# A change to a kernel

A Trainium2 kernel in raw Bass. Each change is traced through the code before it is run; then its result is given, and at the end why.

## The inputs

From the reference program:

~~~python
D_MODEL = 1024
BATCH = 1
SEQ = 512
DEPTH = 1
N_MIXERS = 2
N_HYENA_LAYERS = (DEPTH + N_MIXERS - 1) // N_MIXERS
N_NA_LAYERS = DEPTH // N_MIXERS
GRID_W = 64
RMS_EPS = 1e-6
HY_SHORT_CONV = 3
HY_EMB_DIM = 33
HY_N_BANDS = (HY_EMB_DIM - 1) // 2
HY_FILTER_WIDTH = 64
HY_FAST_DECAY_PCT = 0.3
HY_SLOW_DECAY_PCT = 1.5
HY_DECAY_TARGET = 1e-2
NA_HEADS = 16
NA_HEAD_DIM = D_MODEL // NA_HEADS
NA_KH = 8
NA_KW = 16
FFN_HIDDEN = -(-8 * D_MODEL // (3 * 256)) * 256
DEPTH_2 = 2
CHUNK = 64
N_MEM = 256
A_GROUPS = 4
A_GROUP_DIM = 128
A_WIDTH = A_GROUPS * A_GROUP_DIM
A_BLOCK = 128
FOX_HEADS = 8
FOX_HEAD_DIM = 64
FOX_WIDTH = FOX_HEADS * FOX_HEAD_DIM
Q_BLOCK = 128
POOL_WINDOWS = (2, 4, 8, 16)
POOL_GROUP_DIM = 128
POOL_WIDTH = len(POOL_WINDOWS) * POOL_GROUP_DIM
CONV_WIDTH = 512
CONV_K = 3
MIX_WIDTH = 1024
EVEN_IN = 2 * A_WIDTH + 3 * FOX_WIDTH + FOX_HEADS
ODD_IN = POOL_WIDTH + 3 * CONV_WIDTH
XA_HEADS = 4
XA_HEAD_DIM = 128
XA_WIDTH = XA_HEADS * XA_HEAD_DIM
def setup_inputs(seed=0):
    out = dict(first_inputs(seed))
    for name, value in second_inputs(seed + 1).items():
        if name != "x":
            out[name + "_2"] = value
    return out
def setup_inputs(seed=0):
    import zlib
    import numpy as np
    out = dict(_drawn_inputs(seed))
    spreads = {}
    factors = {'norm_ffn': 2.74,
     'hy_f_b1': 8.0,
     'hy_f_b2': 8.0,
     'hy_f_b3': 8.0,
     'hy_f_freq': 8.0,
     'g_xa_2': 8.0,
     'g_mem_2': 5.503,
     'xa_gq_2': 8.0,
     'xa_gk_2': 8.0,
     'e_g_qn_2': 6.017,
     'e_g_kn_2': 5.236,
     'o_s_pool_2': 2.932}
    for name, (base, spread) in spreads.items():
        noise = np.random.default_rng([zlib.crc32(name.encode()), seed]).standard_normal(out[name].shape)
        drawn = base * np.exp(spread * noise) if base else spread * noise
        out[name] = __import__('jax').numpy.asarray(drawn.astype(out[name].dtype))
    for name, factor in factors.items():
        out[name] = (out[name] * factor).astype(out[name].dtype)
    return out
~~~

## The kernel

This version passes the check below. Parts that the changes do not touch are left out, as marked.

~~~python
import math
from contextlib import ExitStack, contextmanager
import numpy as np
import concourse.bass as bass
from concourse import mybir
P = 128
T = 512
D = 1024
KT = D // P
TT = T // P
FF = -(-(8 * D) // (3 * 256)) * 256
FT = FF // P
M = 256
BLK = 2048
HALF_BLK = BLK // 2
BLK_HALVES = (slice(0, HALF_BLK), slice(HALF_BLK, BLK))
EPS = 1e-6
NEG = -1e30
HEADS, HD = 8, 64
XH, XD = 4, 128
CH = 64
MIXED_AT = 58 * 1024
# ... lines 23 to 31 left out
def param_columns():
    col, at = {}, 0
    for name, n in PARAM_A + PARAM_B:
        col[name] = at
        at += n
    for name in PARAM_64:
        col[name] = at
# ... lines 39 to 70 stand in the diff
    feat = np.concatenate([t[None, :], np.cos(arg), -np.sin(arg)]).astype(f32)[:, even_odd]
    n = even_odd.astype(f64)
    ang = math.pi * ((n[:, None] * (2.0 * np.arange(256) + 1.0)[None, :]) % (2 * NF)) / NF
    fwd = np.stack([np.cos(ang), -np.sin(ang)], 1).reshape(TT, P, 512).transpose(1, 0, 2).reshape(P, BLK)
    inv = np.stack([np.cos(ang.T), -np.sin(ang.T)]) * (2.0 / NF)
# ... lines 76 to 92 stand in the diff
        for j in range(2):
            if h + 1 < XH:
                order.append(("S", h + 1, j))
# ... lines 96 to 100 left out
class Count:
    def __init__(self, sem, step=1):
        self.sem, self.step, self.n, self.i, self.per = sem, step, 0, None, 0
    def value(self, back=0):
        v = self.step * (self.n - back)
        return v if self.i is None else self.i * (self.step * self.per) + v
    def next(self, k=1):
        self.n += k
        return self.value()
@contextmanager
def counted_loop(eng, trips, counts):
    start = {c: c.n for c in counts}
    with eng.Fori(0, trips) as i:
        for c, per in counts.items():
            c.i, c.per = i, per
        yield i
    for c, per in counts.items():
        assert c.n - start[c] == per, (c.sem, c.n - start[c], per)
        c.i, c.n = None, c.n + per * (trips - 1)
def build(nc, ins, out):
# ... lines 121 to 123 left out
    AX = mybir.AxisListType
# ... lines 125 to 127 left out
    def at(name, shape, dtype=F32, offset=None):
        size = 4 * int(np.prod(shape[1:]))
        if offset is None:
            offset = base[0]
            base[0] = -(-(offset + size) // 32) * 32
        assert offset + size <= END, name
        return nc.alloc_sbuf_tensor_at(name, list(shape), dtype, offset=offset)
# ... lines 135 to 139 left out
    small = at("small", [P, 136])
# ... lines 141 to 146 left out
    a_at = base[0]
    a_hi = at("a_hi", [P, KT, T], F32R)
    a_lo = at("a_lo", [P, KT, T], F32R)
    tmp_at = base[0]
    tmp = [at(f"tmp{i}", [P, T]) for i in range(5)]
    rstd = at("rstd", [P, T])
    sumsq_at = base[0]
# ... lines 154 to 161 stand in the diff
    def par(name, k=0, rows=P):
        return param[0:rows, COL[name] + k:COL[name] + k + 1]
    ident = c("ident", P)
    def area(start=None):
        pos = [region if start is None else start]
        def put(name, shape, dtype=F32):
            t = at(name, shape, dtype, offset=pos[0])
            pos[0] += -(-4 * int(np.prod(shape[1:])) // 32) * 32
            return t
        return put, pos
    put, _ = area()
# ... lines 173 to 175 left out
    put, pos = area()
# ... lines 177 to 194 left out
    late_h, _ = area(h3_at)
# ... lines 196 to 203 left out
    net, _ = area(net_at)
# ... lines 205 to 213 left out
    for half, start in enumerate((a_at, eo_at)):
        y_lo_at = start + 8 * 4 * HALF
        y_hi.append(at(f"y_hi{half}", [P, 8, HALF], F32R, offset=start))
        y_lo.append(at(f"y_lo{half}", [P, 8, HALF], F32R, offset=y_lo_at))
        y_raw.append(at(f"y_raw{half}", [P, 8, HALF], offset=y_lo_at))
    put, _ = area()
# ... lines 220 to 248 stand in the diff
    m_hi = put("m_hi", [P, KT, M], F32R)
    m_lo = put("m_lo", [P, KT, M], F32R)
    k_tok = put("k_tok", [P, 2, T])
# ... lines 252 to 263 left out
    late_x, _ = area(mem_at)
    xo_hi = late_x("xo_hi", [P, XH, T], F32R)
    xo_lo = late_x("xo_lo", [P, XH, T], F32R)
    put, _ = area()
# ... lines 268 to 272 left out
    put, _ = area(region + MIXED_AT)
    yo_hi = put("yo_hi", [P, KT, T], F32R)
    yo_lo = put("yo_lo", [P, KT, T], F32R)
    put, _ = area()
    o_tok = put("o_tok", [P, TT, D])
    acc = ctx.enter_context(nc.psum_tensor("acc", [P, 4, 512], F32))
    aux = ctx.enter_context(nc.psum_tensor("aux", [P, 4, 512], F32))
    def sem(name):
        return ctx.enter_context(nc.semaphore(name))
    raw_ready = [sem(f"raw_ready{s}") for s in range(2)]
    raw_clear = sem("raw_clear")
    w_hi_ready = sem("w_hi_ready")
    w_lo_ready = sem("w_lo_ready")
    w_passed = sem("w_passed")
    acc_ready = sem("acc_ready")
    acc_free = sem("acc_free")
    aux_ready = sem("aux_ready")
    aux_free = sem("aux_free")
    act_input = sem("act_input")
    act_result = sem("act_result")
    act_step = sem("act_step")
    sine_ready = sem("sine_ready")
    tap_abs = sem("tap_abs")
    tap_sum = sem("tap_sum")
    eo_hi_ready = sem("eo_hi_ready")
    eo_ready = sem("eo_ready")
    y_hi_ready = sem("y_hi_ready")
    y_lo_ready = sem("y_lo_ready")
    pool_step = sem("pool_step")
    sq_ready = sem("sq_ready")
    pe_input = sem("pe_input")
    dve_step = sem("dve_step")
    out_done = sem("out_done")
    in_x = [sem(f"in_x{j}") for j in range(4)]
    in_ident, in_const, in_filter = sem("in_ident"), sem("in_const"), sem("in_filter")
# ... lines 308 to 314 stand in the diff
    assert DOWN[-1][1] == FT
    n_blocks = [0]
    block_outs = []
    mark, acc_mark = {}, {}
    def small_inputs(eng):
        r = 8
        for name, n in PARAM_A[1:] + PARAM_B:
# ... lines 322 to 324 left out
            dst, r0 = (row_a, r) if r < P else (row_b, r - P)
            eng.dma_start(dst[r0:r0 + n, :], a.rearrange("(r c) -> r c", c=P)).then_inc(in_param, 16)
# ... lines 327 to 332 left out
        for dst, name in ((fw1, "hy_f_w1"), (fw2, "hy_f_w2"), (fw3, "hy_f_w3")):
            eng.dma_start(dst[:, :], ins[name][0]).then_inc(in_filter, 16)
        eng.dma_start(feat[:, :], ins["const_feat"]).then_inc(in_filter, 16)
        eng.dma_start(ca[:, P:NCA], ins["const_a"][:, P:NCA]).then_inc(in_const, 16)
# ... lines 337 to 345 left out
    def _(pe):
        lo_seen, acc_freed, aux_freed = Count(w_lo_ready), Count(acc_free), Count(aux_free)
        inputs, squares = Count(pe_input), Count(sq_ready)
        n_acc, n_aux, scores = [0], [0], [0]
        def block_done(outs):
            block_outs.append(outs + scores[0] if outs else 0)
            if outs:
                scores[0] = 0
        def open_acc(name=None):
            acc_mark[name] = n_acc[0]
            if n_acc[0] >= 4:
                pe.wait_ge(acc_free, acc_freed.next())
            n_acc[0] += 1
            return acc[:, (n_acc[0] - 1) % 4, :]
        def open_aux(name=None):
            if n_aux[0] >= 4:
                pe.wait_ge(aux_free, aux_freed.next())
            mark[name] = n_aux[0]
            n_aux[0] += 1
            return aux[:, (n_aux[0] - 1) % 4, :]
        def aux_result(name):
            pe.wait_ge(aux_free, mark[name] + 1)
        def operand(k=1):
            pe.wait_ge(pe_input, inputs.next(k))
        def second_half():
            pe.wait_ge(w_lo_ready, lo_seen.next())
        def block_in(k, width, whole=False):
            pe.wait_ge(w_lo_ready, lo_seen.next(2 if whole else 1))
            s = len(block_outs) % 2
            return [w[s][:, 0:k * width].rearrange("p (k c) -> p k c", k=k) for w in (w_hi, w_lo)]
        def exact(o, l_hi, l_lo, r_hi, r_lo, start, stop):
            nc.tensor.matmul(o, l_hi, r_hi, start=start, stop=False)
            nc.tensor.matmul(o, l_hi, r_lo, start=False, stop=False)
            return nc.tensor.matmul(o, l_lo, r_hi, start=False, stop=stop)
        def acc_result(name):
            pe.wait_ge(acc_free, acc_mark[name] + 1)
        def wide_block(r_hi, r_lo, kt=KT, outs=2, between=None, wait_from=KT, n=T, rows=P, name=None,
                       inside=None):
            wh, wl = block_in(kt, rows * outs, whole=kt * rows * outs <= HALF_BLK)
            for o in range(outs):
                bank = open_acc((name, o))
                for k in range(kt):
                    if k >= wait_from and o == 0:
                        operand()
                    if inside and o == 1 and k == kt // 2:
                        inside()
                    if o == 0 and k * rows * outs == HALF_BLK:
                        second_half()
                    cs = slice(o * rows, (o + 1) * rows)
                    last = exact(bank[0:rows, 0:n], wh[:, k, cs], wl[:, k, cs], r_hi[:, k, 0:n], r_lo[:, k, 0:n],
                                 k == 0, k == kt - 1)
                last.then_inc(acc_ready, 1)
                if between and o == 0:
                    between()
            block_done(outs)
        def token_blocks(l_hi, l_lo, tiles, name=None, between=None):
            banks = []
            for b in range(2):
                wh, wl = block_in(4, 512)
                for t in range(tiles):
# ... lines 406 to 413 left out
                    if b == 1:
                        last.then_inc(acc_ready, 1)
# ... lines 416 to 420 left out
        def stats(sums=sumsq, wait=True):
            if wait:
                pe.wait_ge(acc_free, n_acc[0] - 2)
            bank = open_aux("stats")
            nc.tensor.matmul(bank, ones[:, :], sums[:, :], start=True, stop=True).then_inc(aux_ready, 1)
        def stats_columns(*sums):
            bank = open_aux("stats_columns")
            for j, s in enumerate(sums):
# ... lines 429 to 435 stand in the diff
                n = part.shape[0]
                last = nc.tensor.transpose(bank[:, j * P:j * P + n], part, ident[0:n, 0:n])
            last.then_inc(aux_ready, 1)
        def plain(name, l, r, rows=P, n=T):
            bank = open_aux(name)
            nc.tensor.matmul(bank[0:rows, 0:n], l, r, start=True, stop=True).then_inc(aux_ready, 1)
        def out_projection(r_hi, r_lo, ready=0, after_first=None):
            for j in range(4):
                wide_block(r_hi, r_lo, wait_from=ready if j == 0 else KT)
# ... lines 445 to 547 left out
        def swiglu():
            wide_block(a_hi, a_lo, inside=stats, wait_from=0)
# ... lines 550 to 556 left out
            for pair in range(4):
                banks = []
                for k0, k1 in DOWN:
                    wh, wl = block_in(k1 - k0, 256)
                    for o in range(2):
                        if k0 == 0:
                            banks.append(open_acc())
                        cs = slice(o * P, (o + 1) * P)
# ... lines 565 to 572 left out
                        if k1 == FT:
                            last.then_inc(acc_ready, 1)
                    if k1 != FT:
                        last.then_inc(w_passed, 1)
                    block_done(2 if k1 == FT else 0)
        swiglu()
        def even_stats():
# ... lines 580 to 585 stand in the diff
                last = nc.tensor.matmul(bank[:, t * P:(t + 1) * P], g_tok[:, t, g * P:(g + 1) * P], w_sp[:, g, :],
                                        start=True, stop=True)
            last.then_inc(aux_ready, 1)
        wide_block(a_hi, a_lo, inside=even_stats, wait_from=0)
        wide_block(a_hi, a_lo)
# ... lines 591 to 637 stand in the diff
                for m in range(2):
                    acc_result((("key", layer), m))
                    transposes(("key", layer, m), [k_tok[:, m, h * P:(h + 1) * P] for h in range(XH)])
            def query_columns():
                bank = open_aux("query_columns")
                for h in range(XH):
                    pe.wait_ge(sq_ready, squares.next())
# ... lines 645 to 650 left out
                last.then_inc(aux_ready, 1)
            aux_result(("mem", layer, 3))
            token_blocks(m_hi, m_lo, 2, name=("key", layer))
            wide_block(a_hi, a_lo, wait_from=0, name=("query", layer, 0))
# ... lines 655 to 688 left out
        wide_block(a_hi, a_lo, inside=stats, wait_from=0)
# ... lines 690 to 708 left out
    def _(dve):
        V = nc.vector
        acc_done, acc_read = Count(acc_ready), Count(acc_free)
        aux_done, aux_read = Count(aux_ready), Count(aux_free)
        to_act, from_act, to_pe, steps = Count(act_input), Count(act_result), Count(pe_input), Count(dve_step)
        n_acc, n_aux = [0], [0]
        exps = Count(exp_ready)
        taps_summed = Count(tap_sum)
        newest = [steps]
        def settle():
            if newest[0].n:
                dve.wait_ge(newest[0].sem, newest[0].value())
# ... lines 721 to 724 left out
        def step(ins):
            signal_with(ins, steps)
            settle()
        def for_act(ins):
            signal_with(ins, to_act)
        def for_pe(ins):
            signal_with(ins, to_pe)
        def acted(k=1):
            dve.wait_ge(act_result, from_act.next(k))
        def take_acc():
            settle()
            dve.wait_ge(acc_ready, acc_done.next())
            n_acc[0] += 1
            return acc[:, (n_acc[0] - 1) % 4, :]
        def free_acc(ins, again=False):
            signal_with(ins, acc_read)
            if again:
                settle()
        def take_aux():
            settle()
            dve.wait_ge(aux_ready, aux_done.next())
            n_aux[0] += 1
            return aux[:, (n_aux[0] - 1) % 4, :]
        def free_aux(ins, again=False):
            signal_with(ins, aux_read)
            if again:
                settle()
# ... lines 752 to 764 left out
        def root(dst, src, n, scratch, psum=True, last=step, eps=EPS):
            for j, ins in enumerate(inverse_root(dst, src, n, scratch, psum, eps)):
                (last if j == 2 else step)(ins)
# ... lines 768 to 770 left out
        def halve(hi, lo, src, last=for_pe):
            last(V.tensor_tensor(lo, src, hi.bitcast(F32), ALU.subtract))
# ... lines 773 to 783 left out
        def add_square(k, sums, square, last=None):
# ... lines 785 to 789 left out
        def residual(next_gain, after_second=None):
            add = lambda k, bank: V.tensor_tensor(x[:, k, :], x[:, k, :], bank, ALU.add)
            normed_sum(add, next_gain, after_second)
        def normed_sum(add, next_gain, after_second=None):
# ... lines 794 to 887 left out
        def signal_sums(in_acc, last=for_act):
# ... lines 889 to 919 left out
        for half in range(2):
# ... lines 921 to 933 left out
        signal_sums(True, last=step)
# ... lines 935 to 964 left out
        def final_residual():
            gains = slice(COL["norm_final"], COL["norm_final"] + KT), slice(COL["g_mix_2"], COL["g_mix_2"] + KT)
            step(V.tensor_tensor(small[:, 80:80 + KT], param[:, gains[0]], param[:, gains[1]], ALU.mult))
            late = []
# ... lines 969 to 982 left out
        rcol = small[:, 40:44]
        rms1 = tmp[4]
        s1, s12 = tmp[0][:, :], tmp[1][:, :]
# ... lines 986 to 992 stand in the diff
            acted()
        free_aux(V.tensor_copy(w_sp[:, :, :].rearrange("p g t -> p (g t)"), take_aux()), again=True)
        for_pe(V.memset(w_sp[CH:P, :, 0:CH], 0.0))
        root(rms1[:, :], rms1[:, :], D, NEWTON, psum=False)
        for k in range(KT):
# ... lines 998 to 1003 stand in the diff
            step(V.tensor_reduce(small[:, 56 + 4 * t:60 + 4 * t], tmp[2][:, :].rearrange("p (g c) -> p g c", g=4),
                                 axis=AX.X, op=ALU.add))
        root(tmp[3][:, 0:16], small[:, 56:72], P, (tmp[0][:, 0:16], tmp[1][:, 0:16]), psum=False)
        for t in range(TT):
            for g in range(4):
                v = g_tok[:, t, g * P:(g + 1) * P]
# ... lines 1010 to 1075 stand in the diff
            root(small[:, 20:22], small[:, 22:24], D, (small[:, 24:26], small[:, 26:28]), psum=False)
            for j in range(4):
                bank = take_aux()
# ... lines 1079 to 1085 left out
        def heads(ap):
            return ap.rearrange("p (h c) -> p h c", h=XH)
        def cross(layer):
# ... lines 1089 to 1091 left out
            banks = []
# ... lines 1093 to 1099 left out
            for m in range(2):
                scale = small[:, 32 + 4 * m:36 + 4 * m].rearrange("p (h one) -> p h one", one=1).to_broadcast([P, XH, P])
# ... lines 1102 to 1128 left out
            def normalize_pending():
                while pending:
                    h, j = pending.pop()
                    i = (2 * h + j) % 4
                    dve.wait_ge(exp_ready, exps.next())
                    ri = small[:, 16 + 2 * j:18 + 2 * j]
                    step(V.reciprocal(ri, small[:, 8 + 2 * i:10 + 2 * i]))
                    V.tensor_scalar(xp[i][:, 0, :], xp[i][:, 0, :], ri[:, 0:1], None, ALU.mult)
                    free_acc(V.tensor_scalar(xp[i][:, 1, :], xp[i][:, 1, :], ri[:, 1:2], None, ALU.mult))
# ... lines 1138 to 1178 left out
            step(V.tensor_tensor(pooled[g][:, 0:16], src[:, 16:32], c("invcnt", 16, 16 * g), ALU.mult))
# ... lines 1180 to 1217 left out
    def _(act):
        S = nc.scalar
        evac, results, steps, inputs = Count(acc_free), Count(act_result), Count(act_step), Count(act_input)
        outs_done, passed = Count(acc_ready), Count(w_passed)
        raw = [Count(r, 16) for r in raw_ready]
        n_split = [0]
        def split_next():
            b = n_split[0]
            if b >= len(block_outs):
                return
            act.wait_ge(raw_ready[b % 2], raw[b % 2].next())
            if b >= 2:
                outs = block_outs[b - 2]
                if outs:
                    act.wait_ge(acc_ready, outs_done.next(outs))
                else:
                    act.wait_ge(w_passed, passed.next())
            for half in BLK_HALVES:
                S.activation(w_hi[b % 2][:, half], w_raw[b % 2][:, half], ACT.Copy).then_inc(w_hi_ready, 1)
            n_split[0] += 1
        def result(ins):
            ins.then_inc(act_result, 1)
        def step(ins):
            ins.then_inc(act_step, 1)
            act.wait_ge(act_step, steps.next())
        def given(k=1):
            act.wait_ge(act_input, inputs.next(k))
        def evacuated(k=1):
            act.wait_ge(acc_free, evac.next(k))
        def new_x(k, gain, also=None):
# ... lines 1248 to 1254 left out
        def residual(gain, blocks=4, per=2, after_second=None):
# ... lines 1256 to 1377 left out
        for half in range(2):
# ... lines 1379 to 1409 left out
            S.activation(tmp[k % 2][:, :], x[:, k, :], ACT.Square, scale=par("norm_final", k))
        swiglu(lambda k: new_x(k, small[:, 80 + k:81 + k], also=final_square))
        for dst, src in ((w_sp[:, :, :], ins["e_w_s_2"][0].rearrange("g t s -> t g s")),
# ... lines 1413 to 1419 stand in the diff
            if i % 2:
                split_next()
            evacuated()
            result(S.activation(u_t[:, i, :], tmp[i % 2][:, :], ACT.Gelu_apprx_tanh))
        split_next()
        for t in range(TT):
            if t == TT - 1:
                split_next()
# ... lines 1428 to 1462 stand in the diff
            act.wait_ge(in_mem[layer], 16)
            for m in range(2):
                ins_ = S.activation(xq_hi[:, 2 * m:2 * m + 2, :].rearrange("p a b -> p (a b)"), mem[:, m, :], ACT.Square,
                                    accum_out=small[:, 22 + m:23 + m])
            result(ins_)
            for j in range(4):
                n = mark[("mem", layer, j)]
                act.wait_ge(aux_ready, n + 1)
                for e in range(2):
                    k = 2 * j + e
                    ins_ = S.activation(m_hi[:, k, :], aux[:, n % 4, e * M:(e + 1) * M], ACT.Copy,
                                        scale=par("g_mem_2", 8 * layer + k))
# ... lines 1475 to 1477 left out
        def cross(layer):
            def acc_bank(name):
                n = acc_mark[name]
                act.wait_ge(acc_ready, n + 1)
                return acc[:, n % 4, :]
            def aux_bank(name):
                n = mark[name]
                act.wait_ge(aux_ready, n + 1)
                return aux[:, n % 4, :]
            def query(i):
                bank = acc_bank((("query", layer, i // 2), i % 2))
                S.activation(sq_xq[:, i, :], bank, ACT.Square).then_inc(sq_ready, 1)
# ... lines 1490 to 1606 left out
    def _(sp):
# ... lines 1608 to 1619 left out
        def wide(w, c0, width=256, k0=0, k1=KT):
            load(rows(w)[:, k0:k1, c0:c0 + width], k1 - k0)
        def token(w, c0):
            for b in range(2):
                wide(w, c0, 512, 4 * b, 4 * b + 4)
# ... lines 1625 to 1658 left out
            wide(ins["hy_w_out"][0], 256 * j)
        swiglu(ins["ffn_w_gate"][0], ins["ffn_w_up"][0], ins["ffn_w_down"][0])
        w = ins["e_w_in_2"][0]
        for c0 in (0, 256):
            wide(w, c0)
        token(w, 512)
        for c0 in (1024, 1280, 1536, 1792):
            wide(w, c0)
        wide(w, 2560, 8)
        token(w, 2048)
        for j in range(4):
            wide(ins["e_w_out_2"][0], 256 * j)
        cross(0)
        swiglu(ins["w_gate_2"][0], ins["w_up_2"][0], ins["w_down_2"][0])
        w = ins["o_w_in_2"][0]
        for c0 in (0, 256):
# ... lines 1675 to 1683 left out
        for k in range(KT):
            sp.wait_ge(aux_free, mark[("out", k)] + 1)
# ... lines 1686 to 1689 left out
def kernel(**inputs):
# ... lines 1691 to 1695 left out
    arrays, ins = {}, {}
    given = {n: _np.ascontiguousarray(a) for n, a in inputs.items() if not n.startswith("na_")}
    for name, a in {**given, **shape_constants()}.items():
        arrays[f"in_{name}"] = a
        ins[name] = nc.dram_tensor(f"in_{name}", a.shape, _mybir.dt.from_np(a.dtype), kind="ExternalInput").ap()
# ... lines 1701 to 1704 left out
~~~

## The check

Each version is built for the chip and then run in the instruction-level simulator with its race detector on. The run must end, and the outputs must be finite and agree with the reference within bounds. A version can fail by a data race, a semaphore race, a deadlock, NaN or inf, wrong values, a read of memory that it has not written, or a refusal by the build. The simulator fills memory that was never written with NaN and refuses most reads of bytes that still belong to an earlier tile. The race detector takes semaphore waits and drains, with what follows from them, as order. Queue order serves between TensorE's matmuls and transposes, except in the row-tile case below; on another engine it does not order a compute instruction's write after an earlier compute instruction's read, whatever the distance. It also counts as data races, when nothing orders them, two engines on one PSUM bank and 32-partition quadrant, reads included; two matmuls from different row tiles of one tiling mode into one bank and quadrant; and two Pool instructions in which different Q7 cores both read or both write the same 16 partitions, the cores being counted from each operand's start partition. A wait on an engine's compute instruction covers its earlier compute instructions. Most reads of SBUF or PSUM bytes last written under another tensor's name are refused, padding included.

## Change 1, to the kernel above

~~~diff
--- before.py
+++ after.py
@@ -39,32 +39,22 @@
         at += 1
     return col, at
 COL, NCOL = param_columns()
-CA = {"ident": 0, "mask": 128, "hsel": 256, "xsel": 384, "invcnt": 400, "negt": 464}
-NCA = 468
+CA = {"ident": 0, "mask": 128, "invcnt": 256, "negt": 320}
+NCA = 324
 def shape_constants():
     f32, f64 = np.float32, np.float64
     p = np.arange(P)
     a = np.zeros((P, NCA), f32)
     a[:, 0:128] = np.eye(P)
     a[:, 128:256] = np.where(p[None, :] <= p[:, None], 0.0, NEG)
-    for i in range(8):
-        a[:64, 256 + 16 * i + 2 * i] = 1.0
-        a[64:, 256 + 16 * i + 2 * i + 1] = 1.0
-    for i in range(4):
-        a[:, 384 + 4 * i + i] = 1.0
     for g, w in enumerate((2, 4, 8, 16)):
-        a[:, 400 + 16 * g:416 + 16 * g] = (1.0 / np.minimum(np.arange(16) + 1, w)).astype(f32)
+        a[:, 256 + 16 * g:272 + 16 * g] = (1.0 / np.minimum(np.arange(16) + 1, w)).astype(f32)
     even_odd = np.concatenate([np.arange(0, T, 2), np.arange(1, T, 2)])
     t = np.linspace(0.0, 1.0, T, dtype=f32)
     for n in range(TT):
-        a[:, 464 + n] = -t[even_odd[n * P:(n + 1) * P]]
-    b = np.zeros((16, 2560), f32)
-    for i in range(8):
-        b[2 * i, 128 * i:128 * i + 64] = 1.0
-        b[2 * i + 1, 128 * i + 64:128 * i + 128] = 1.0
-        b[i, 1024 + 128 * i:1152 + 128 * i] = 1.0
-    for i in range(4):
-        b[i, 2048 + 128 * i:2176 + 128 * i] = 1.0
+        a[:, 320 + n] = -t[even_odd[n * P:(n + 1) * P]]
+    b = np.zeros((40, HEADS), f32)
+    b[0:HEADS] = b[32:32 + HEADS] = np.eye(HEADS)
     w = f32(2.0 * math.pi) * np.arange(T, dtype=f32) / f32(T)
     bands = np.linspace(1e-4, 15, 16, dtype=f32)
     arg = bands[:, None] * w[None, :]
@@ -76,17 +66,19 @@
     inv = inv.reshape(4, P, T).transpose(1, 0, 2).reshape(P, BLK)
     return {"const_a": a, "const_b": b, "const_feat": feat,
             "const_fwd": np.ascontiguousarray(fwd, f32), "const_inv": np.ascontiguousarray(inv, f32)}
-def interleave(heads, tiles):
-    order = [("S", 0, j) for j in range(tiles)]
-    for h in range(heads):
-        for j in range(tiles):
-            order.append(("T", h, j))
-            if h + 1 < heads:
-                order.append(("S", h + 1, j))
-        order.append(("O", h, 0))
+TAPS_AFTER = {2: (0, 0), 3: (0, 1), 4: (0, 2), 5: (0, 3), 7: (1, 0), 8: (1, 1), 9: (1, 2), 10: (1, 3)}
+PAIRS = HEADS // 2
+def fox_steps(late):
+    order = [("S", 0, qt) for qt in range(TT)]
+    for p in range(PAIRS):
+        for qt in range(TT):
+            step = [("T", p, qt)]
+            if p + 1 < PAIRS:
+                step.insert(0 if late else 1, ("S", p + 1, qt))
+            order += step
+        order.append(("O", p, 0))
     return order
-TAPS_AFTER = {2: (0, 0), 3: (0, 1), 4: (0, 2), 5: (0, 3), 7: (1, 0), 8: (1, 1), 9: (1, 2), 10: (1, 3)}
-FOX_ORDER = interleave(HEADS, TT)
+FOX_PE, FOX_DVE = fox_steps(False), fox_steps(True)
 def cross_steps():
     order = [("S", 0, 0), ("S", 0, 1)]
     for h in range(XH):
@@ -154,8 +146,7 @@
     sumsq = at("sumsq", [P, T])
     sq_at = base[0]
     sq = at("sq", [P, T])
-    decay_hi = at("decay_hi", [8, T], F32R, offset=sumsq_at)
-    decay_lo = at("decay_lo", [8, T], F32R, offset=sq_at)
+    decay_r = at("decay_r", [40, T], F32R, offset=sumsq_at)
     region = base[0]
     def c(name, n, lo=0):
         return ca[:, CA[name] + lo:CA[name] + lo + n]
@@ -220,29 +211,42 @@
     h_hi = put("h_hi", [P, FT, T], F32R)
     h_lo = put("h_lo", [P, FT, T], F32R)
     put, pos = area()
-    q_t = put("q_t", [P, 4, T])
-    k_t = put("k_t", [P, 4, T])
-    v_tok = put("v_tok", [P, TT, T])
-    u_at = pos[0]
     u_t = put("u_t", [P, 4, T])
     g_tok = put("g_tok", [P, TT, T])
-    w_sp = put("w_sp", [P, 4, P])
-    gv_bc = put("gv_bc", [P, T])
-    bs_bc = put("bs_bc", [P, 4, P])
-    cb_e = put("const_b_even", [16, 1024])
-    sel_r = put("sel_r", [8, 1024], F32R)
+    late, _ = area()
+    k_hi = late("k_hi", [P, 4, T], F32R)
+    k_lo = late("k_lo", [P, 4, T], F32R)
+    q_hi = put("q_hi", [P, 4, T], F32R)
+    q_lo = put("q_lo", [P, 4, T], F32R)
+    v_at = pos[0]
+    v_hi = put("v_hi", [P, TT, PAIRS, 3 * HD], F32R)
+    v_lo = put("v_lo", [P, TT, PAIRS, 3 * HD], F32R)
+    late, _ = area(v_at)
+    q_raw = late("q_raw", [P, TT, T])
+    k_raw = late("k_raw", [P, TT, T])
+    head_sq = late("head_sq", [P, TT, T])
+    sel_r = put("sel_r", [40, HEADS], F32R)
     ident_r = put("ident_r", [P, P], F32R)
     mask_r = put("mask_r", [P, P], F32R)
     assert pos[0] <= region + MIXED_AT
     put, pos = area(region + MIXED_AT)
-    sq_at_q, sq_at_k = pos[0] + 8192, pos[0] + 16384 + 8192
+    late, _ = area(pos[0] + 8192)
+    w_sp = late("w_sp", [P, 4, P])
+    gv_bc = late("gv_bc", [P, T])
+    bs_bc = late("bs_bc", [P, 4, P])
+    late, _ = area(pos[0] + 16384 + 8192)
+    sel_raw = late("sel_raw", [40, HEADS])
     ye_hi = put("ye_hi", [P, KT, T], F32R)
     ye_lo = put("ye_lo", [P, KT, T], F32R)
-    sq_q = at("sq_q", [P, 4, T], offset=sq_at_q)
-    sq_k = at("sq_k", [P, 4, T], offset=sq_at_k)
-    late, _ = area(u_at)
-    pt_e = late("pt_e", [P, TT, T])
-    prob_e = [late(f"prob_e{i}", [P, P * (i + 1)]) for i in range(TT)]
+    late, _ = area(tmp_at)
+    def by_pair(ap):
+        return ap.rearrange("p (i j d) -> p i j d", i=PAIRS, j=2)
+    def one_of_pair(v, t, j):
+        return v[:, t, :, P * j:P * j + HD]
+    prob_e = [[late(f"prob_e{j}{i}", [P, P * (i + 1)]) for i in range(TT)] for j in range(2)]
+    late, _ = area(a_at)
+    pt_hi = late("pt_hi", [P, 2, TT, T], F32R)
+    pt_lo = late("pt_lo", [P, 2, TT, T], F32R)
     put, pos = area()
     mem_at = pos[0]
     mem = put("mem", [P, 2, D])
@@ -308,7 +312,7 @@
     in_gain, in_param = sem("in_gain"), sem("in_param")
     in_half = [sem(f"in_half{h}") for h in range(2)]
     in_even, in_pool = sem("in_even"), sem("in_pool")
-    in_x_again, in_sel = sem("in_x_again"), sem("in_sel")
+    in_x_again = sem("in_x_again")
     in_mem = [sem(f"in_mem{n}") for n in range(2)]
     exp_ready = sem("exp_ready")
     DOWN = [(0, 8), (8, 15), (15, 22)]
@@ -429,7 +433,7 @@
                 for t in range(TT):
                     last = nc.tensor.matmul(bank[:, TT * j + t:TT * j + t + 1], s[:, t * P:(t + 1) * P], ones[:, 0:1],
                                             start=True, stop=True)
-            last.then_inc(aux_ready, 1)
+            last.then_inc(aux_ready, 2)
         def transposes(name, parts):
             bank = open_aux(name)
             for j, part in enumerate(parts):
@@ -580,6 +584,7 @@
             stats()
             stats(tmp[4], wait=False)
             stats_columns(sumsq, tmp[4])
+            open_aux("spare")
         def gmlp(g):
             bank = open_aux(("gmlp", g))
             for t in range(TT):
@@ -591,47 +596,56 @@
         pe.wait_ge(in_even, 16 * 5)
         transposes("w_sp", [w_sp[:, g, :] for g in range(4)])
         token_blocks(a_hi, a_lo, TT)
-        for _ in range(2):
-            wide_block(a_hi, a_lo)
+        token_blocks(a_hi, a_lo, TT, name="q")
         operand(2)
         for g in range(4):
             gmlp(g)
-        for _ in range(2):
-            wide_block(a_hi, a_lo)
-        bank = open_aux("qk_stats")
-        for i in range(8):
-            pe.wait_ge(sq_ready, squares.next())
-            last = nc.tensor.matmul(bank[0:16, :], c("hsel", 16, 16 * i), (sq_q if i < 4 else sq_k)[:, i % 4, :],
-                                    start=i == 0, stop=i == 7)
-        last.then_inc(aux_ready, 1)
-        wide_block(a_hi, a_lo, outs=1, rows=8)
-        token_blocks(a_hi, a_lo, TT)
-        operand(5)
-        for i in (0, 4, 1, 5, 2, 6, 3, 7):
-            plain(("head_scale", i), cb_e[0:16, P * i:P * (i + 1)], tmp[4][0:16, :])
-        for what, h, qt in FOX_ORDER:
-            i, rows = h // 2, slice(64 * (h % 2), 64 * (h % 2) + 64)
+        def head_transposes(name, raw):
+            acc_result((name, TT - 1))
+            for i in range(PAIRS):
+                transposes((name, i), [raw[:, t, i * P:(i + 1) * P] for t in range(TT)])
+        token_blocks(a_hi, a_lo, TT, name="k", between=lambda: head_transposes("q", q_raw))
+        wh, wl = block_in(KT, 8, whole=True)
+        bank = open_acc("f")
+        open_acc("f spare")
+        for k in range(KT):
+            last = exact(bank[0:8, :], wh[:, k, :], wl[:, k, :], a_hi[:, k, :], a_lo[:, k, :], k == 0, k == KT - 1)
+        last.then_inc(acc_ready, 2)
+        block_done(2)
+        token_blocks(a_hi, a_lo, TT, name="v", between=lambda: head_transposes("k", k_raw))
+        operand()
+        aux_result(("k", PAIRS - 1))
+        assert n_acc[0] % 2 == 0 and n_aux[0] % 2 == 0
+        for what, p, qt in FOX_PE:
+            n = P * (qt + 1)
             if what == "S":
-                if qt == 0:
-                    aux_result(("head_scale", 4 + i))
-                bank = open_acc(("S", h, qt))
-                scores[0] += 1
-                n = P * (qt + 1)
-                nc.tensor.matmul(bank[:, 0:n], q_t[rows, i, qt * P:n], k_t[rows, i, 0:n], start=True, stop=False)
-                nc.tensor.matmul(bank[:, qt * P:n], ident_r[:, :], mask_r[:, :], start=False, stop=False)
-                sel = sel_r[0:8, P * h:P * (h + 1)]
-                nc.tensor.matmul(bank[:, 0:n], sel, decay_hi[0:8, 0:n], start=False, stop=False)
-                nc.tensor.matmul(bank[:, 0:n], sel, decay_lo[0:8, 0:n], start=False, stop=True).then_inc(acc_ready, 1)
+                banks = [open_acc(("S", p, qt, j)) for j in range(2)]
+                scores[0] += 2
+                for l, r in ((q_hi, k_hi), (q_hi, k_lo), (q_lo, k_hi)):
+                    for j in range(2):
+                        rows = slice(HD * j, HD * (j + 1))
+                        nc.tensor.matmul(banks[j][:, 0:n], l[rows, p, qt * P:n], r[rows, p, 0:n],
+                                         start=l is q_hi and r is k_hi, stop=False)
+                for j in range(2):
+                    nc.tensor.matmul(banks[j][:, qt * P:n], ident_r[:, :], mask_r[:, :], start=False, stop=False)
+                    h = 2 * p + j
+                    nc.tensor.matmul(banks[j][:, 0:n], sel_r[0:40, h:h + 1].to_broadcast([40, P]), decay_r[0:40, 0:n],
+                                     start=False, stop=True).then_inc(acc_ready, 1)
             elif what == "T":
-                acc_result(("S", h, qt))
-                transposes(("T", h, qt), [prob_e[qt][:, kt * P:(kt + 1) * P] for kt in range(qt + 1)])
+                acc_result(("S", p, qt, 1))
+                for j in range(2):
+                    transposes(("T", p, qt, j), [prob_e[j][qt][:, kt * P:(kt + 1) * P] for kt in range(qt + 1)])
             else:
-                aux_result(("T", h, TT - 1))
-                bank = open_aux(("O", h))
-                for kt in range(TT):
-                    last = nc.tensor.matmul(bank[:, kt * P:T], v_tok[:, kt, i * P:(i + 1) * P], pt_e[:, kt, kt * P:T],
-                                            start=kt == 0, stop=kt == TT - 1)
-                last.then_inc(aux_ready, 1)
+                aux_result(("T", p, TT - 1, 1))
+                if p == 0:
+                    acc_result(("v", TT - 1))
+                for j in range(2):
+                    cs = slice(HD * j, HD * j + P)
+                    bank = open_aux(("O", p, j))
+                    for kt in range(TT):
+                        last = exact(bank[:, kt * P:T], v_hi[:, kt, p, cs], v_lo[:, kt, p, cs],
+                                     pt_hi[:, j, kt, kt * P:T], pt_lo[:, j, kt, kt * P:T], kt == 0, kt == TT - 1)
+                    last.then_inc(aux_ready, 1)
         out_projection(ye_hi, ye_lo, ready=4, after_first=lambda: memory_transposes(0))
         def cross(layer):
             def key_transposes():
@@ -986,7 +1000,13 @@
         free_aux(V.tensor_copy(s1, take_aux()), again=True)
         free_aux(V.scalar_tensor_tensor(s12, s1, EPS, take_aux(), ALU.mult, ALU.add), again=True)
         root(rstd[:, :], s12, D, NEWTON, psum=False, eps=EPS * EPS)
-        free_aux(V.tensor_copy(small[:, 44:52], take_aux()[:, 0:8]), again=True)
+        bank = take_aux()
+        take_aux()
+        ins = V.tensor_copy(small[:, 44:52], bank[:, 0:8])
+        ins.then_inc(aux_free, 2)
+        aux_read.next(2)
+        newest[0] = aux_read
+        settle()
         step(V.tensor_copy(rms1[:, :], s1))
         for i in range(4):
             free_acc(V.tensor_tensor(tmp[i % 2][:, :], take_acc(), rstd[:, :], ALU.mult))
@@ -998,6 +1018,8 @@
             step(V.scalar_tensor_tensor(x[:, k, :], x[:, k, :], par("norm_final", k), rms1[:, :], ALU.mult, ALU.mult))
         step(V.scalar_tensor_tensor(small[:, 48:52], small[:, 44:48], EPS, small[:, 48:52], ALU.mult, ALU.add))
         root(rcol, small[:, 48:52], D, (small[:, 52:56], small[:, 56:60]), psum=False, eps=EPS * EPS)
+        eps_of = small[:, 76:80]
+        step(V.tensor_scalar(eps_of, small[:, 48:52], EPS / D, EPS * EPS * EPS, ALU.mult, ALU.add))
         for t in range(TT):
             free_acc(V.tensor_scalar(tmp[t % 2][:, :], take_acc(), rcol[:, t:t + 1], None, ALU.mult))
             acted()
@@ -1010,66 +1032,98 @@
                 ins = V.scalar_tensor_tensor(v, v, tmp[3][:, 4 * t + g:4 * t + g + 1], gv_bc[:, g * P:(g + 1) * P],
                                              ALU.mult, ALU.mult)
         for_pe(ins)
-        for i in range(4):
-            free_acc(V.tensor_tensor(q_t[:, i, :], take_acc(), rstd[:, :], ALU.mult))
+        def by_head(ap):
+            return ap.rearrange("p (h d) -> p h d", h=HEADS)
+        def normalized_heads(raw):
+            sums, mult, half, square = [tmp[4][:, 32 * i:32 * (i + 1)] for i in range(4)]
+            banks = []
+            for first, end in ((0, 3), (3, 4)):
+                for t in range(first, end):
+                    banks.append(take_acc())
+                    acted()
+                    step(V.tensor_reduce(sums[:, 8 * t:8 * t + 8], by_head(head_sq[:, t, :]), axis=AX.X, op=ALU.add))
+                cs = slice(8 * first, 8 * end)
+                by_time = sums[:, cs].rearrange("p (t h) -> p t h", h=HEADS)
+                step(V.scalar_tensor_tensor(by_time, by_time, 1.0 / HD,
+                                            eps_of[:, first:end].rearrange("p (t one) -> p t one", one=1)
+                                            .to_broadcast([P, end - first, HEADS]), ALU.mult, ALU.add))
+                root(mult[:, cs], sums[:, cs], 1, (half[:, cs], square[:, cs]), psum=False, eps=0.0)
+                for t in range(first, end):
+                    scale = mult[:, 8 * t:8 * t + 8].rearrange("p (h one) -> p h one", one=1).to_broadcast([P, HEADS, HD])
+                    free_acc(V.tensor_tensor(by_head(raw[:, t, :]), by_head(banks[t]), scale, ALU.mult))
+        def heads_low(hi, lo, gain):
+            for i in range(PAIRS):
+                bank = take_aux()
+                acted()
+                free_aux(V.scalar_tensor_tensor(lo[:, i, :], bank, gain, hi[:, i, :].bitcast(F32), ALU.mult, ALU.subtract))
+        step(V.tensor_scalar(small[:, 1:2], par("e_g_qn_2"), HD ** -0.5, None, ALU.mult))
+        normalized_heads(q_raw)
         for g in range(4):
-            t0, t1 = tmp[0][:, :], tmp[1][:, :]
-            free_aux(V.tensor_tensor(t0.rearrange("p (n t) -> p n t", n=TT), take_aux().rearrange("p (n t) -> p n t", n=TT),
-                                     bs_bc[:, g:g + 1, :].to_broadcast([P, TT, P]), ALU.add), again=True)
-            for_act(V.tensor_tensor(t1, t0, u_t[:, g, :], ALU.mult))
+            bank = take_aux()
+            step(V.tensor_tensor(bank.rearrange("p (n t) -> p n t", n=TT), bank.rearrange("p (n t) -> p n t", n=TT),
+                                 bs_bc[:, g:g + 1, :].to_broadcast([P, TT, P]), ALU.add))
+            for_act(V.tensor_tensor(u_t[:, g, :], bank, u_t[:, g, :], ALU.mult))
             acted()
-            halve(ye_hi[:, g, :], ye_lo[:, g, :], t1)
-        for i in range(4):
-            free_acc(V.tensor_tensor(k_t[:, i, :], take_acc(), rstd[:, :], ALU.mult))
-        root(tmp[4][0:16, :], take_aux()[0:16, :], HD, (tmp[2][0:16, :], tmp[3][0:16, :]), last=for_pe)
+            free_aux(V.tensor_tensor(ye_lo[:, g, :], u_t[:, g, :], ye_hi[:, g, :].bitcast(F32), ALU.subtract))
+        heads_low(q_hi, q_lo, small[:, 1:2])
+        normalized_heads(k_raw)
         f0, f1, f2, one = [t[0:8, :] for t in tmp[0:4]]
-        free_acc(V.tensor_tensor(f0, take_acc()[0:8, :], rstd[0:8, :], ALU.mult), again=True)
+        take_acc()
+        f_bank = acc[:, (n_acc[0] - 1) % 4, :]
+        take_acc()
+        ins = V.tensor_tensor(f0, f_bank[0:8, :], rstd[0:8, :], ALU.mult)
+        ins.then_inc(acc_free, 2)
+        acc_read.next(2)
+        newest[0] = acc_read
+        settle()
         for_act(V.tensor_scalar(f0, f0, small[0:8, 0:1], None, ALU.add))
         step(V.memset(one, 1.0))
+        step(V.memset(decay_r[:, :].bitcast(F32), 0.0))
         acted()
         step(V.scalar_tensor_tensor(f0, f0, 0.0, f2, ALU.min, ALU.subtract))
         step(V.tensor_tensor_scan(f1, one, f0, 0.0, ALU.mult, ALU.add))
-        step(V.tensor_scalar(decay_hi[:, :], f1, -1.0, None, ALU.mult))
-        for_act(V.scalar_tensor_tensor(decay_lo[:, :], f1, -1.0, decay_hi[:, :].bitcast(F32), ALU.mult, ALU.subtract))
+        step(V.tensor_scalar(decay_r[0:8, :], f1, -1.0, None, ALU.mult))
+        step(V.scalar_tensor_tensor(decay_r[32:40, :], f1, -1.0, decay_r[0:8, :].bitcast(F32), ALU.mult, ALU.subtract))
         step(V.tensor_copy(ident_r[:, :], ident))
         step(V.tensor_copy(mask_r[:, :], c("mask", P)))
-        step(V.tensor_scalar(small[:, 1:2], par("e_g_qn_2"), HD ** -0.5, None, ALU.mult))
-        dve.wait_ge(in_sel, 32)
-        for j in range(2):
-            step(V.tensor_copy(sel_r[:, j * T:(j + 1) * T], tmp[2 + j][0:8, :]))
+        for_pe(V.tensor_copy(sel_r[:, :], sel_raw[:, :]))
+        heads_low(k_hi, k_lo, par("e_g_kn_2"))
+        for t, value in ((v_hi, 1.0), (v_lo, 0.0)):
+            step(V.memset(t[:, :, :, HD:2 * HD].bitcast(F32), value))
         for t in range(TT):
-            free_acc(V.tensor_scalar(v_tok[:, t, :], take_acc(), rcol[:, t:t + 1], None, ALU.mult))
-        for i in range(4):
-            for dst, gain in ((q_t, small[:, 1:2]), (k_t, par("e_g_kn_2"))):
-                free_aux(V.scalar_tensor_tensor(dst[:, i, :], dst[:, i, :], gain, take_aux(), ALU.mult, ALU.mult))
-        pending = []
-        def normalize_pending():
-            while pending:
-                qt = pending.pop()
-                acted()
-                step(V.reciprocal(small[:, 16 + qt:17 + qt], small[:, 12 + qt:13 + qt]))
-                free_acc(V.tensor_scalar(prob_e[qt][:, :], prob_e[qt][:, :], small[:, 16 + qt:17 + qt], None, ALU.mult))
-        for what, h, qt in FOX_ORDER:
+            bank = take_acc()
+            acted()
+            for j in range(2):
+                ins = V.scalar_tensor_tensor(one_of_pair(v_lo, t, j), by_pair(bank)[:, :, j, :], rcol[:, t:t + 1],
+                                             one_of_pair(v_hi, t, j).bitcast(F32), ALU.mult, ALU.subtract)
+            free_acc(ins)
+        def two_banks(take):
+            take()
+            n = (n_acc if take is take_acc else n_aux)[0] - 1
+            take()
+            return (acc if take is take_acc else aux)[:, n % 4:n % 4 + 2, :]
+        for what, p, qt in FOX_DVE:
             n = P * (qt + 1)
             if what == "S":
-                bank = take_acc()
-                for_act(V.tensor_reduce(small[:, 8 + qt:9 + qt], bank[:, 0:n], axis=AX.X, op=ALU.max, negate=True))
-                normalize_pending()
-                pending.append(qt)
-                if h == 0 and qt == TT - 1:
-                    normalize_pending()
+                banks = two_banks(take_acc)
+                acc_read.next(2)
+                for_act(V.tensor_reduce(small[:, 8 + 2 * qt:10 + 2 * qt], banks[:, :, 0:n], axis=AX.X, op=ALU.max, negate=True))
             elif what == "T":
-                bank = take_aux()
-                free_aux(V.tensor_copy(pt_e[:, 0:qt + 1, qt * P:n], bank[:, 0:n].rearrange("p (k q) -> p k q", k=qt + 1)))
+                banks = two_banks(take_aux)
+                acted()
+                for j in range(2):
+                    to = slice(0, qt + 1), slice(qt * P, n)
+                    ins = V.tensor_tensor(pt_lo[:, j, to[0], to[1]], banks[:, j, 0:n].rearrange("p (k q) -> p k q", k=qt + 1),
+                                          pt_hi[:, j, to[0], to[1]].bitcast(F32), ALU.subtract)
+                    free_aux(ins)
             else:
-                normalize_pending()
-                bank = take_aux()
-                pair = tmp[(h // 2) % 2]
-                rows = slice(64 * (h % 2), 64 * (h % 2) + 64)
-                free_aux(V.tensor_copy(pair[rows, :], bank[rows, :]), again=True)
-                if h % 2:
-                    step(V.tensor_copy(ye_hi[:, 4 + h // 2, :], pair[:, :]))
-                    halve(ye_hi[:, 4 + h // 2, :], ye_lo[:, 4 + h // 2, :], pair[:, :])
+                for j in range(2):
+                    bank = take_aux()
+                    o_rows, s_rows = [slice(HD * r, HD * (r + 1)) for r in (j, 1 - j)]
+                    step(V.reciprocal(rstd[o_rows, :], bank[s_rows, :]))
+                    free_aux(V.tensor_tensor(sq[o_rows, :], bank[o_rows, :], rstd[o_rows, :], ALU.mult))
+                acted()
+                halve(ye_hi[:, 4 + p, :], ye_lo[:, 4 + p, :], sq[:, :])
         def memory(layer):
             acted()
             step(V.tensor_scalar(small[:, 28:30], small[:, 22:24], EPS / D, EPS * EPS, ALU.mult, ALU.add))
@@ -1413,7 +1467,7 @@
                          (gv_bc[:, :], ins["e_g_v_2"].to_broadcast([P, T])),
                          (bs_bc[:, :, :].rearrange("p g t -> p (g t)"),
                           ins["e_b_s_2"].rearrange("a g t -> a (g t)").to_broadcast([P, T])),
-                         (cb_e[:, :], ins["const_b"][:, 0:1024]),
+                         (sel_raw[:, :], ins["const_b"]),
                          (small[0:8, 0:1], ins["e_b_f_2"].rearrange("a h -> h a"))):
             act.dma_start(dst, src).then_inc(in_even, 16)
         for i in range(4):
@@ -1428,35 +1482,61 @@
             evacuated()
             step(S.activation(g_tok[:, t, :], tmp[t % 2][:, :], ACT.Gelu_apprx_tanh))
             result(S.activation(tmp[2][:, :], g_tok[:, t, :], ACT.Square))
-        def squares(dst, src):
-            for i in range(4):
-                if i % 2:
-                    split_next()
-                evacuated()
-                S.activation(dst[:, i, :], src[:, i, :], ACT.Square).then_inc(sq_ready, 1)
-        squares(sq_q, q_t)
+        def raw_squares(name):
+            split_next()
+            for t in range(TT):
+                n = acc_mark[(name, t)]
+                act.wait_ge(acc_ready, n + 1)
+                result(S.activation(head_sq[:, t, :], acc[:, n % 4, :], ACT.Square))
+            evac.next(TT)
+            split_next()
+        def heads_high(name, hi, gain):
+            for i in range(PAIRS):
+                n = mark[(name, i)]
+                act.wait_ge(aux_ready, n + 1)
+                result(S.activation(hi[:, i, :], aux[:, n % 4, :], ACT.Copy, scale=gain))
+        raw_squares("q")
         for g in range(4):
             given()
-            result(S.activation(ye_hi[:, g, :], tmp[1][:, :], ACT.Copy))
-        squares(sq_k, k_t)
+            result(S.activation(ye_hi[:, g, :], u_t[:, g, :], ACT.Copy))
+        heads_high("q", q_hi, small[:, 1:2])
+        raw_squares("k")
         split_next()
-        evac.next()
+        evac.next(2)
         given()
         step(S.activation(tmp[1][0:8, :], tmp[0][0:8, :], ACT.Abs))
         step(S.activation(tmp[2][0:8, :], tmp[1][0:8, :], ACT.Exp, scale=-1.0))
         result(S.activation(tmp[2][0:8, :], tmp[2][0:8, :], ACT.Ln, bias=1.0))
-        given()
-        for j in range(2):
-            act.dma_start(tmp[2 + j][0:8, :], ins["const_b"][0:8, 1024 + j * T:1024 + (j + 1) * T]).then_inc(in_sel, 16)
-        for _ in range(2):
-            split_next()
-        evac.next(4)
-        for what, h, qt in FOX_ORDER:
+        split_next()
+        heads_high("k", k_hi, par("e_g_kn_2"))
+        for t in range(TT):
+            n = acc_mark[("v", t)]
+            act.wait_ge(acc_ready, n + 1)
+            for j in range(2):
+                ins_ = S.activation(one_of_pair(v_hi, t, j), by_pair(acc[:, n % 4, :])[:, :, j, :], ACT.Copy,
+                                    scale=small[:, 40 + t:41 + t])
+            result(ins_)
+        evac.next(TT)
+        split_next()
+        for what, p, qt in FOX_PE:
+            n = P * (qt + 1)
             if what == "S":
                 given()
-                evac.next()
-                result(S.activation(prob_e[qt][:, :], acc[:, acc_mark[("S", h, qt)] % 4, 0:P * (qt + 1)], ACT.Exp,
-                                    bias=small[:, 8 + qt:9 + qt], accum_out=small[:, 12 + qt:13 + qt]))
+                for j in range(2):
+                    evac.next()
+                    bank = acc[:, acc_mark[("S", p, qt, j)] % 4, 0:n]
+                    S.activation(prob_e[j][qt][:, :], bank, ACT.Exp, bias=small[:, 8 + 2 * qt + j:9 + 2 * qt + j])\
+                        .then_inc(acc_free, 1)
+            elif what == "T":
+                m = mark[("T", p, qt, 0)]
+                act.wait_ge(aux_ready, m + 2)
+                for j in range(2):
+                    ins_ = S.activation(pt_hi[:, j, 0:qt + 1, qt * P:n],
+                                        aux[:, (m + j) % 4, 0:n].rearrange("p (k q) -> p k q", k=qt + 1), ACT.Copy)
+                result(ins_)
+            else:
+                act.wait_ge(aux_free, mark[("O", p, 1)] + 1)
+                result(S.activation(ye_hi[:, 4 + p, :], sq[:, :], ACT.Copy))
         def load_memory(layer):
             act.dma_start(mem[:, :, :], ins["mem_2"][0].rearrange("(m p) d -> p m d", p=P)).then_inc(in_mem[layer], 16)
         def memory(layer):
~~~

### Trace

1. Hunks in order.
 - The `CA` and `const_b` constants shrink: `const_b` becomes [40, 8] and the head selectors go.
 - `FOX_ORDER` becomes `FOX_PE` and `FOX_DVE`, over head pairs.
 - `decay_hi` and `decay_lo` become `decay_r` [40, T] at `sumsq_at`.
 - The even-layer SBUF map changes: split `q_hi/q_lo`, `k_hi/k_lo`, `v_hi/v_lo`, raw tiles, `sel_raw`, `prob_e` at `tmp_at`, `pt_hi/pt_lo` at `a_at`.
 - `in_sel` goes.
 - `stats_columns` increments `aux_ready` by 2, with a spare aux slot.
 - PE: q and k become `token_blocks`, f becomes an explicit block with a spare bank, and fox works in pairs.
 - DVE: `eps_of`, `normalized_heads`, `heads_low`, new decay, v halves and fox loop.
 - ACT: `sel_raw` DMA, `raw_squares`, `heads_high`, v halves and fox loop.
 - The final hunk ends inside ACT. No hunk touches `def _(sp)`.

2. Constants. `CA` has ident 0, mask 128, invcnt 256 to 319 and negt 320 to 323, so `NCA = 324` fits. `in_even` carries w_sp, gv_bc, bs_bc, sel_raw and b_f, five DMAs, and PE waits `16 * 5`. `sel_raw` [40, 8] matches `const_b` [40, 8].

3. Space, with offsets from `region` in KiB. u_t 0, g_tok 8; k_hi 0, k_lo 8; q_hi 16, q_lo 24; v_hi 32 to 44, v_lo 44 to 56; q_raw 32, k_raw 40, head_sq 48 to 56. sel_r adds 32 bytes, ident_r and mask_r 512 each: 57344 + 1056 = 58400, below 58 * 1024 = 59392. `prob_e` needs 2 * (1+2+3+4) * 512 = 10240 bytes, exactly five tmp tiles. `pt_hi` is 2 * 4 * 2048 = 16 KiB, the size of `a_hi`. It fits.

4. Does an overlay overwrite live data? ACT writes k_hi over u_t after `aux_ready` for `("k", i)`. Those transposes follow the frees of k's banks, which DVE issues after its last u_t subtraction and later settles. v_hi covers q_raw and the first half of k_raw. ACT writes it after all `heads_high("k")` waits, so the transposes have read both. head_sq lies under v_lo only, and DVE both reads the former and writes the latter. sel_raw at 58 + 24 = 82 is past ye_lo[:, 0:4], which ends there; DVE copies it to sel_r before the fox writes. No overwrite appears.

5. Spare slots. PE opens stats n, stats n+1, columns n+2 and spare n+3; increments are 1 + 1 + 2 = 4. DVE takes four and frees 1 + 1 + 2 = 4. For f, PE opens two and increments 2; DVE takes two and frees 2; ACT's `evac.next(2)` agrees, and `block_done(2)` agrees with the two `acc_ready` counts. The counts balance.

6. Can the fox order stall? First trips: PE issues S(0,0) to S(0,3), each two banks; S(0,2) waits for ACT's two frees of S(0,0). Then PE has T(0,0), S(1,0), while DVE takes S(1,0), T(0,0). PE's T(0,0) needs only freed aux slots and the exps, so S(1,0) follows and DVE meets it. ACT does T(0,0), which needs only `aux_ready`, and gives the result that DVE awaits later. Middle O(0,0): PE waits for DVE's frees of T(0,3), DVE normalizes sq, ACT waits `aux_free` and returns hi. In the last pair no S remains. It does not hang.

7. Row tiles: for j = 1 the score matmuls read rows 64 to 127 into `banks[1]`, and the selector matmul reads rows 0 to 39 into the same bank. Are they left unordered? Between them stands `ident_r`, a full 128-row matmul into that bank. It spans every row group, so queue order chains the first to it and it to the second. The two heads' own streams go to different banks. This closes on printed lines.

8. decay_r is zeroed over 40 rows, then rows 0 to 7 and 32 to 39 are written. sel_r holds the identity at 0 to 7 and 32 to 39, zeros elsewhere, so the K = 40 product gives hi + lo for head h. v columns: j = 0 reads 0:128 (v0, ones) and j = 1 reads 64:192 (ones, v1), all written. `s_rows` picks the ones half. Correct.

9. Now the weight blocks that feed q. PE calls `token_blocks(a_hi, a_lo, TT, name="q")`, whose lines are `for b in range(2)` and `wh, wl = block_in(4, 512)`, so the 2048 columns of the slot are viewed as "p (k c)" with 4 k-tiles of 512 output columns. What does SP put there? After `token(w, 512)` it runs `for c0 in (1024, 1280, 1536, 1792): wide(w, c0)`. `wide` with defaults loads `rows(w)[:, 0:8, c0:c0 + 256]`: 8 k-tiles of 256 columns.

10. By hand. Block 4 of this layer (counting 0,1 = u and 2,3 = gate) holds k = 0..7 of columns 1024 to 1279. PE's kk = 0 view, columns 0:511, is k0's 256 columns followed by k1's 256 columns. It multiplies both by activation k-tile 0. kk = 1 is k2 and k3 weights against activation k-tile 1, and so on. Block 5 (columns 1280 to 1535) is used against activation tiles 4 to 7. The q sums therefore pair weight rows with the wrong activation rows. Blocks 6 and 7 do the same to k from 1536 and 1792.

11. Is the count at least aligned? SP: 2 + 2 + 4 + 1 + 2 = 11 blocks. PE: 2 + 2 + 2 + 2 + 1 + 2 = 11. Each is 2048 columns wide except f (8 * 8), and f and v meet `wide(w, 2560, 8)` and `token(w, 2048)`. So nothing stalls and every byte read is written; only q and k have mixed layout. Could a left-out line repair it? SP's lines for this layer are printed in full and no hunk reaches them.

12. Size of the error: q and k are renormalized per head, so they stay finite and of normal scale, but directions are unrelated to the reference. Gains `e_g_qn_2` and `e_g_kn_2` are scaled by 6.017 and 5.236, so the softmax is sharp and picks other tokens. Four of the eight mixed channels of `ye` change, and the residual carries this to the output.

13. Weighing: ordering, counts and space close in the traced places. The layout mismatch between SP's `wide` loads and PE's `block_in(4, 512)` for q and k is certain on every schedule and gives finite values. The forecast is wrong values.

Verdict before the run: it gives wrong values (chance of passing: 4 in 100).

### Result

The version failed with a data race.

~~~text
PsumBankConflict: PSUM bank conflict (core 0): PE WRITE(acc) and the earlier PE WRITE(acc) both use PSUM bank 3, partitions 0-31, and nothing orders them: the earlier instruction is PE instruction #3436 and engine PE is only synchronized with PE instructions through #3406. PSUM collision: two Tensor Engine matmuls from different row tiles (stationary operands at SBUF partitions 64 and 0, tiling mode 64x128) write the same PSUM bank quadrant (partitions 0-127 and 0-127) without ordering. The PE array runs different row tiles of one tiling mode concurrently; on trn2 this is NRT error 1004 (PSUM_COLLISION) at 4 or more fp32 columns per matmul and silently wrong sums at 1-2 columns.
Prior Instruction I-3119 :  PE Matmult out=[dt.float32@acc_set+1536:[[2048, 128], [1, 128]]] in=[dt.float32r@k_hi_114_set+131072:[[2048, 64], [1, 128]], dt.float32r@q_lo_117_set+131072:[[2048, 64], [1, 128]]] start_tensor_calc=False stop_tensor_calc=False tile_size=(64, 128) tile_position=(64, 0) 
Current Instruction I-3123 :  PE Matmult out=[dt.float32@acc_set+1536:[[2048, 128], [1, 128]]] in=[dt.float32r@decay_r_70_set:[[512, 40], [1, 128]], dt.float32r@sel_r_123_set+1:[[8, 40], [0, 128]]] start_tensor_calc=False stop_tensor_calc=True tile_size=(64, 128) tile_position=(0, 0)  update:S[acc_ready]++1
~~~

## Trying a fix

The message names two PE writes of acc bank 3. I-3119 multiplies `k_hi` by `q_lo` at row 64; I-3123 multiplies `decay_r` by `sel_r` over 40 rows at row 0. Both run in mode 64x128. The change's `sel_r[0:40, ...]` line set this off. The full `ident_r` matmul stands between them without a semaphore, and order reaches only #3406, so step 7's chain fails. A repair needs a wait or an explicit drain, or no second row tile of that mode in the bank. A 128-row selector, zero outside its two identities, runs full-array like `ident_r`, which drew no complaint, and serves both heads without a wait. Steps 9 and 10 rightly found a separate fault: SP loads q and k as 256-column blocks where PE takes token blocks. `token` at 1024 and 1536 supplies them.

~~~diff
--- before.py
+++ after.py
@@ -54,5 +54,5 @@
     for n in range(TT):
         a[:, 320 + n] = -t[even_odd[n * P:(n + 1) * P]]
-    b = np.zeros((40, HEADS), f32)
+    b = np.zeros((P, HEADS), f32)
     b[0:HEADS] = b[32:32 + HEADS] = np.eye(HEADS)
     w = f32(2.0 * math.pi) * np.arange(T, dtype=f32) / f32(T)
@@ -147,5 +147,5 @@
     sq_at = base[0]
     sq = at("sq", [P, T])
-    decay_r = at("decay_r", [40, T], F32R, offset=sumsq_at)
+    decay_r = at("decay_r", [P, T], F32R, offset=sumsq_at)
     region = base[0]
     def c(name, n, lo=0):
@@ -226,5 +226,5 @@
     k_raw = late("k_raw", [P, TT, T])
     head_sq = late("head_sq", [P, TT, T])
-    sel_r = put("sel_r", [40, HEADS], F32R)
+    sel_r = put("sel_r", [P, HEADS], F32R)
     ident_r = put("ident_r", [P, P], F32R)
     mask_r = put("mask_r", [P, P], F32R)
@@ -236,5 +236,5 @@
     bs_bc = late("bs_bc", [P, 4, P])
     late, _ = area(pos[0] + 16384 + 8192)
-    sel_raw = late("sel_raw", [40, HEADS])
+    sel_raw = late("sel_raw", [P, HEADS])
     ye_hi = put("ye_hi", [P, KT, T], F32R)
     ye_lo = put("ye_lo", [P, KT, T], F32R)
@@ -630,5 +630,5 @@
                     nc.tensor.matmul(banks[j][:, qt * P:n], ident_r[:, :], mask_r[:, :], start=False, stop=False)
                     h = 2 * p + j
-                    nc.tensor.matmul(banks[j][:, 0:n], sel_r[0:40, h:h + 1].to_broadcast([40, P]), decay_r[0:40, 0:n],
+                    nc.tensor.matmul(banks[j][:, 0:n], sel_r[:, h:h + 1].to_broadcast([P, P]), decay_r[:, 0:n],
                                      start=False, stop=True).then_inc(acc_ready, 1)
             elif what == "T":
@@ -1743,6 +1743,6 @@
             wide(w, c0)
         token(w, 512)
-        for c0 in (1024, 1280, 1536, 1792):
-            wide(w, c0)
+        for c0 in (1024, 1536):
+            token(w, c0)
         wide(w, 2560, 8)
         token(w, 2048)
~~~

With 128 rows the selector product leaves the 64-row mode, so each score bank sees one row tile of that mode. The existing memset zeroes all of `decay_r`, and the whole of `sel_r` is copied from the enlarged constant. Bytes per partition stay equal. Two `token` calls give the same four blocks, so counts hold. The remaining risk is the rest of the paired loop, which ran little before the stop; its printed waits close. Chance of passing: 82 in 100.

The patched version passed the check.

The pass confirms that the race is gone and shows no second failure in the paired loop; the patched version was not run on a chip. The 128-row selector cures the fault, since in the 64-row mode the row tile at 0 no longer writes the odd head's bank. No wait is added and both heads keep one selector; only its 40-row extent is given up. The `token` hunk was not tested alone. Its four blocks equal the four `wide` blocks in number and size, not in layout: each holds four k-tiles of 512 columns in place of eight k-tiles of 256.

## Why change 1 failed

By the check's text, queue order does not serve between matmuls of different row tiles of one tiling mode in one bank and quadrant. Before the change the odd head had the same two start rows, but its selector, `sel_r[0:8, ...]`, had 8 rows against the scores' 64, so presumably another tiling mode.

Two matmuls from different row tiles of one tiling mode that write one bank and quadrant at the same time do collide on trn2, by the Trainium skill's PSUM page. The run does not show whether a full-row matmul between them keeps them apart on a chip.

The trace in hindsight. Step 7 raised this very pair and closed it wrongly: "It spans every row group, so queue order chains the first to it and it to the second." That was a guess about the array. The check states that queue order fails across row tiles of one tiling mode in one bank and quadrant, and grants no exception for a full-row matmul in between. Step 7 should have been the forecast, since the score matmuls run before any output can be compared.

Steps 9 to 11 found a separate fault that the printed code supports. The matmul lines of `token_blocks` are left out, so the pairing with activation tiles in step 10 is inferred from `block_in(4, 512)` and `token`. The race stopped the run first, so the wrong values never showed. The patched version mends it together with the race. Step 13's ordering that "close[s] in the traced places" falls with step 7.

To carry over. When a change adds or resizes matmuls over part of the rows, write down each stationary operand's start partition and row count per PSUM bank and quadrant. Two different row tiles of one tiling mode in one bank and quadrant need a wait or an explicit drain between them; without one, give them separate banks or quadrants, the same start row, or another tiling mode for one of them, such as a full-row operand; a full-row matmul between them does not count for this checker.
